# A change to a kernel

A Trainium2 kernel in Tile for eight cores. Each change is traced through the code before it is run; then its result is given, and at the end why.

## The inputs

From the reference program:

~~~python
D_MODEL = 1024
BATCH = 1
SEQ = 1024
DEPTH = 2
N_MIXERS = 2
BLK = 128
ROPE_THETA = 500000.0
EPS = 1e-6
NEG_INF = -1e30
DILATED_GROUPS = ((128, 1), (512, 4), (2048, 16))
A_N_GROUPS = len(DILATED_GROUPS)
A_HEAD_DIM = 128
A_HEADS = D_MODEL // A_HEAD_DIM
A_WIDTH = A_HEADS * A_HEAD_DIM
A_ROT = A_HEAD_DIM // 4
A_QKV = 3 * A_N_GROUPS * A_WIDTH
A_IN = A_QKV + A_WIDTH
B_HEADS = 8
B_HEAD_DIM = 64
B_WIDTH = B_HEADS * 2 * B_HEAD_DIM
B_ROT = B_HEAD_DIM // 4
B_IN = 4 * B_WIDTH
N_A_LAYERS = (DEPTH + 1) // 2
N_B_LAYERS = DEPTH // 2
kernel_name = "hybrid_dilated_diff_gated_trunk"
_drawn_inputs = setup_float32
def setup_float32(seed: int = 0) -> dict:
    key = jax.random.key(0)
    ks = jax.random.split(key, 10)
    f32 = jnp.float32
    x = jax.random.normal(ks[0], (BATCH, SEQ, D_MODEL), f32)
    a_norm = 1.0 + 0.02 * jax.random.normal(ks[1], (N_A_LAYERS, D_MODEL), f32)
    a_w_in = jax.random.normal(ks[2], (N_A_LAYERS, D_MODEL, A_IN), f32) * D_MODEL ** -0.5
    a_w_out = jax.random.normal(ks[3], (N_A_LAYERS, A_WIDTH, D_MODEL), f32) * A_WIDTH ** -0.5
    b_norm = 1.0 + 0.02 * jax.random.normal(ks[4], (N_B_LAYERS, D_MODEL), f32)
    b_w_in = jax.random.normal(ks[5], (N_B_LAYERS, D_MODEL, B_IN), f32) * D_MODEL ** -0.5
    b_lambda = 0.1 * jax.random.normal(ks[6], (N_B_LAYERS, 4, B_HEAD_DIM), f32)
    b_subln = 1.0 + 0.02 * jax.random.normal(ks[7], (N_B_LAYERS, 2 * B_HEAD_DIM), f32)
    b_w_out = jax.random.normal(ks[8], (N_B_LAYERS, B_WIDTH, D_MODEL), f32) * B_WIDTH ** -0.5
    final_norm = 1.0 + 0.02 * jax.random.normal(ks[9], (D_MODEL,), f32)
    return {"x": x, "a_norm": a_norm, "a_w_in": a_w_in, "a_w_out": a_w_out,
            "b_norm": b_norm, "b_w_in": b_w_in, "b_lambda": b_lambda,
            "b_subln": b_subln, "b_w_out": b_w_out, "final_norm": final_norm}
def setup_float32(seed=0):
    import zlib
    import numpy as np
    out = dict(_drawn_inputs(seed))
    spreads = {}
    factors = {'a_norm': 8.0, 'b_norm': 3.839, 'b_subln': 7.499, 'final_norm': 2.85}
    for name, (base, spread) in spreads.items():
        noise = np.random.default_rng([zlib.crc32(name.encode()), seed]).standard_normal(out[name].shape)
        drawn = base * np.exp(spread * noise) if base else spread * noise
        out[name] = __import__('jax').numpy.asarray(drawn.astype(out[name].dtype))
    for name, factor in factors.items():
        out[name] = (out[name] * factor).astype(out[name].dtype)
    return out
def setup_inputs():
    return {k: jnp.asarray(v).astype(jnp.bfloat16) for k, v in setup_float32(0).items()}
~~~

## The kernel

This version passes the check below. Parts that the changes do not touch are left out, as marked.

~~~python
import math
from contextlib import ExitStack
import ml_dtypes
import numpy as np
import concourse.bass as bass
from concourse import mybir
F16 = mybir.dt.float16
BF = mybir.dt.bfloat16
F32 = mybir.dt.float32
ACT = mybir.ActivationFunctionType
ALU = mybir.AluOpType
AX = mybir.AxisListType
GROUPS = [list(range(8))]
# ... lines 14 to 18 left out
def _rope(rot):
    inv = 1.0 / (THETA ** (np.arange(0, rot, 2, dtype=np.float32) / rot))
    ang = np.arange(1024, dtype=np.float32)[:, None] * inv[None, :].astype(np.float32)
    return np.cos(ang).T, np.sin(ang).T
def _tables():
    c, s = _rope(32)
    orders = [
        np.arange(1024),
        np.arange(1024).reshape(2, 128, 4).transpose(0, 2, 1).reshape(-1),
    ]
    ra = np.zeros((32, 2, 2, 1024), np.float16)
    for i, o in enumerate(orders):
# ... lines 31 to 34 left out
    c, s = _rope(16)
    rb = np.zeros((128, 2, 1024), np.float16)
    rb[:, 0] = 1.0
    for h in (0, 64):
        rb[h:h + 8, 0] = c
        rb[h + 8:h + 16, 0] = c
        rb[h:h + 8, 1] = -s
        rb[h + 8:h + 16, 1] = s
    return ra, rb
def _masks():
    q = np.arange(128)[:, None]
    k = np.arange(128)[None, :]
    same = k % 4 == q % 4
    m = np.zeros((128, 6, 128), np.float32)
    m[:, 0] = -1e30
    m[:, 1] = m[:, 3] = np.where(k <= q, 0, -1e30)
    m[:, 2] = np.where(k >= q, 0, -1e30)
    m[:, 4] = np.where(same, 0, -1e30)
    m[:, 5] = np.where(same & (k <= q), 0, -1e30)
    return m
def _perms():
    p = np.arange(128)
    e = np.zeros((128, 2, 4, 128), np.float32)
    for i in range(4):
        e[p, 0, i, 32 * i + p // 4] = 1
        e[p, 1, i, 4 * (p % 32) + i] = 1
    s = np.zeros((128, 2, 4), np.float32)
    s[p, 0, p % 4] = 1
    s[p, 1, p // 32] = 1
    return e, s
def kernel(tc, ins, outs):
    nc = tc.nc
    pe, dve, act, pool, sp = nc.tensor, nc.vector, nc.scalar, nc.gpsimd, nc.sync
    ra_np, rb_np = _tables()
    ra_d = nc.inline_tensor(ra_np, name="rope_a")
    rb_d = nc.inline_tensor(rb_np, name="rope_b")
    mk_d = nc.inline_tensor(_masks().astype(ml_dtypes.bfloat16), name="masks")
# ... lines 72 to 77 stand in the diff
    pid = sp.partition_id()
    with ExitStack() as es:
# ... lines 80 to 85 stand in the diff
        xv = ins["x"][0].rearrange("(h r t) d -> r t h d", h=2, r=8)
        for ch in range(2):
            sp.dma_start(out=x_own[ch * 64:(ch + 1) * 64, :, :],
                         in_=xv[bass.ds(pid, 1), :, :, ch * 512:(ch + 1) * 512].rearrange("o t h f -> (o t) h f"))
        ident = cst.tile([128, 128], F16, name="ident")
        identb = cst.tile([128, 128], BF, name="identb")
        pairs = cst.tile([128, 128], F32, name="pairs")
        masks = cst.tile([128, 6, 128], BF, name="masks")
        g_a = cst.tile([128, 8], BF, name="g_a")
        g_b = cst.tile([128, 8], BF, name="g_b")
        nhalf = cst.tile([128, 1], F32, name="nhalf")
        pool.memset(nhalf[:], -0.5)
# ... lines 98 to 103 stand in the diff
            sp.dma_start(out=w_a[:, :, s, :],
                         in_=wsrc[:, :, s, bass.ds(pid, 1), :].rearrange("p c h d -> p c (h d)"))
        ra = cst.tile([32, 2, 2, 1024], F16, name="ra")
        rb = cst.tile([128, 2, 1024], F16, name="rb")
        load_wa(0)
        load_wa(1)
        w_b = cst.tile([128, 8, 4, 128], BF, name="w_b")
        wbsrc = ins["b_w_in"][0].rearrange("(c p) (s h d) -> p c s h d", p=128, s=4, h=8)
# ... lines 112 to 121 stand in the diff
        dve.tensor_copy(g_af[:], g_a[:])
# ... lines 123 to 128 stand in the diff
            act.activation(jk[:], x, ACT.Square, scale=1.0 / 32, accum_out=msq[:])
            pp = bank("c", (128, 1), name="pp")
            pe.matmul(pp[:], pairs[:], msq[:], start=True, stop=True)
            rs = cst.tile([128, 1], F32, name=nm + "r")
            dve.tensor_scalar(rs[:], pp[:], EPS, None, op0=ALU.add)
            rq = cst.tile([128, 1], F32, name=nm + "q")
            pool.tensor_tensor(rq[:], rs[:], nhalf[:], op=ALU.pow)
            return rq
        def norm_T(x, rq, gf, dst, nm):
            xn = wk.tile([128, 512], F16, name="xn")
            dve.tensor_scalar(xn[:], x, rq[:], None, op0=ALU.mult)
            tp = bank("c", (128, 4, 2, 64), F16, name="tp")
            for k in range(4):
                pe.transpose(tp[:, k, :, :].rearrange("p a b -> p (a b)"), xn[:, k * 128:(k + 1) * 128], ident[:])
            hm = cst.tile([128, 8, 64], F16, name=nm + "h")
            dve.tensor_tensor(hm[:].rearrange("p (a k) t -> p a k t", a=2), tp[:].rearrange("p k a t -> p a k t"),
                              gf[:].rearrange("p (a k) -> p a k", a=2).unsqueeze(3).to_broadcast([128, 2, 4, 64]), op=ALU.mult)
            with tc.collective(replica_groups=GROUPS, shared_outs=[dst[:, 0:4], dst[:, 4:8]], sems=2) as cc:
                inc = [cc.remote_dma_broadcast_einops(dst[:, 4 * i:4 * i + 4], hm[:, 4 * i:4 * i + 4], remote_sem=cc.sems[i],
                                                      repeat="R p c f -> S p c R f") for i in range(2)]
# ... lines 149 to 156 stand in the diff
                sp.dma_start(out=ra[:], in_=ra_d[:, :, :, :])
                sp.dma_start(out=identb[:], in_=idb_d[:, :])
                sp.dma_start(out=pmove[:], in_=pe_d[:, :, :, :])
                sp.dma_start(out=ppick[:], in_=ps_d[:, :, :])
                load_wa(3)
                load_wa(4)
                sp.dma_start(out=masks[:], in_=mk_d[:, :, :])
                for s in (6, 7, 2, 5, 8, 9):
# ... lines 165 to 177 stand in the diff
        qT = [cst.tile([128, 1024], F16, name=f"qT{g}") for g in range(3)]
# ... lines 179 to 188 stand in the diff
                i, o = p[:].rearrange("p (m r) -> p r m", r=4), dst[:, sl].rearrange("p (r m) -> p r m", r=4)
            act.activation(o, i, ACT.Copy, scale=SA if t == 0 else 1.0)
            tab = ra[:, min(g, 1), :, sl]
            sw = wk.tile([32, 512], F16, name="sw")
            dve.stream_shuffle(sw[:], dst[0:32, sl], swapA)
            u = wk.tile([32, 512], F16, name="u")
            t2 = wk.tile([32, 512], F16, name="t2")
            dve.tensor_tensor(u[:], dst[0:32, sl], tab[:, 0, :], op=ALU.mult)
            dve.tensor_tensor(t2[:], sw[:], tab[:, 1, :], op=ALU.mult)
            dve.tensor_tensor(dst[0:32, sl], u[:], t2[:], op=ALU.add)
        own = [cst.tile([128, 2, 2, 4], F32, name=f"own{h}") for h in range(2)]
        s12 = [cst.tile([128, 2, 2, 4], F32, name=f"s12{h}") for h in range(2)]
        Ps = {}
        def scores(g, h):
            P = wk.tile([128, 4, 256], F16, name="P", bufs=5)
            Ps[g, h] = P
            mk = masks[:, 4:6, :] if g == 2 else masks[:, 2:4, :]
            def nmax(n, w=1):
                return own[h][:, 0, 0, n:n + w] if g == 0 else s12[h][:, 0, g - 1, n:n + w]
            def total(n):
                return own[h][:, 0, 1, n:n + 1] if g == 0 else s12[h][:, 1, g - 1, n:n + 1]
            def query(n):
                return qT[g][:, (h * 4 + n) * 128:(h * 4 + n + 1) * 128]
            k4 = kT[g][:].rearrange("p (h n m) -> p n h m", h=2, n=4)
            if h == 0 and g > 0:
                sc = bank("b", (128, 4, 128), name="sc")
                pe.matmul(sc[:], identb[:], mk[:, 1, :].unsqueeze(1).to_broadcast([128, 4, 128]), start=True, stop=False, skip_group_check=True)
                for n in range(4):
                    pe.matmul(sc[:, n, :], query(n), k4[:, n, 0, :], start=False, stop=n == 3, skip_group_check=True)
                dve.tensor_reduce(nmax(0, 4), sc[:], axis=AX.X, op=ALU.max, negate=True)
                for n in range(4):
                    act.activation(P[:, n, 128:256], sc[:, n, :], ACT.Exp, bias=nmax(n), accum_out=total(n))
                return
            for n0 in range(0, 4, 2):
                sc = bank("b", (128, 2, 256), name="sc")
                m2 = flat(mk).unsqueeze(1).to_broadcast([128, 2, 256])
                edge = g == 0 and h == 0 and n0 == 0
                pe.matmul(sc[:], identb[:], m2, start=True, stop=False, skip_group_check=True)
                for i in range(2):
                    n = n0 + i
                    if g == 0:
                        k0 = (h * 4 + n - 1) * 128
                        if edge and i == 0:
                            pe.matmul(sc[:, i, :], query(n), kT[0][:, 0:128].unsqueeze(1).to_broadcast([128, 2, 128]), start=False, stop=i == 1, skip_group_check=True)
                        else:
                            pe.matmul(sc[:, i, :], query(n), kT[0][:, k0:k0 + 256], start=False, stop=i == 1, skip_group_check=True)
                    else:
                        pe.matmul(sc[:, i, :], query(n), k4[:, n, :, :], start=False, stop=i == 1, skip_group_check=True)
# ... lines 237 to 241 left out
                for i in range(2):
                    n = n0 + i
                    lo = 128 if edge and i == 0 else 0
                    act.activation(P[:, n, lo:256], sc[:, i, lo:256], ACT.Exp, bias=nmax(n), accum_out=total(n))
        e12 = [cst.tile([128, 2, 4], F32, name=f"e12{h}") for h in range(2)]
        oth = [cst.tile([128, 2, 2, 4], F32, name=f"oth{h}") for h in range(2)]
        def reorder(h, L):
            X = wk.tile([128, 4, 2, 4], F32, name="X")
            dve.tensor_tensor(X[:], own[h][:, L].rearrange("p k n -> p n k").unsqueeze(3).to_broadcast([128, 4, 2, 4]),
                              ppick[:, L].unsqueeze(1).unsqueeze(1).to_broadcast([128, 4, 2, 4]), op=ALU.mult)
            pq = bank("c", (128, 2, 4), name="pq")
            for i in range(4):
                pe.matmul(pq[:], pmove[:, L, i, :], X[:, i], start=i == 0, stop=i == 3)
            act.copy(oth[h][:, 1 - L], pq[:])
        def stats12(h):
            o = own[h]
            dve.tensor_tensor(o[:, 1, 0, :], s12[h][:, 0, 0, :], s12[h][:, 0, 1, :], op=ALU.min)
            for g in range(2):
                dve.tensor_tensor(e12[h][:, g, :], o[:, 1, 0, :], s12[h][:, 0, g, :], op=ALU.subtract)
            act.activation(e12[h][:], e12[h][:], ACT.Exp)
            f = wk.tile([128, 2, 4], F32, name="f12")
            dve.tensor_tensor(f[:], e12[h][:], s12[h][:, 1, :, :], op=ALU.mult)
            dve.tensor_tensor(o[:, 1, 1, :], f[:, 0, :], f[:, 1, :], op=ALU.add)
            reorder(h, 1)
        def weights(h):
            o, ot = own[h], oth[h]
            M = wk.tile([128, 2, 4], F32, name="M")
            dve.tensor_tensor(M[:], o[:, :, 0, :], ot[:, :, 0, :], op=ALU.min)
            e = wk.tile([128, 2, 2, 4], F32, name="e")
            dve.tensor_tensor(e[:, 0], M[:], o[:, :, 0, :], op=ALU.subtract)
            dve.tensor_tensor(e[:, 1], M[:], ot[:, :, 0, :], op=ALU.subtract)
            act.activation(e[:], e[:], ACT.Exp)
            f = wk.tile([128, 2, 2, 4], F32, name="f")
            dve.tensor_tensor(f[:, 0], e[:, 0], o[:, :, 1, :], op=ALU.mult)
            dve.tensor_tensor(f[:, 1], e[:, 1], ot[:, :, 1, :], op=ALU.mult)
            den = wk.tile([128, 2, 4], F32, name="den")
            dve.tensor_tensor(den[:], f[:, 0], f[:, 1], op=ALU.add)
            dve.reciprocal(den[:], den[:])
            w = cst.tile([128, 3, 4], F32, name=f"wt{h}")
            w12 = wk.tile([128, 4], F32, name="w12")
            dve.tensor_tensor(w[:, 0, :], e[:, 0, 0, :], den[:, 0, :], op=ALU.mult)
# ... lines 283 to 324 stand in the diff
            dve.tensor_tensor(Uw[:], Us[g, h][:], w[:, g, :].unsqueeze(2).to_broadcast([128, 4, 128]), op=ALU.mult)
            return Uw
        def merge(h, Uw):
            Y = bank("c", name="Y")
            for g in range(3):
                for n in range(4):
                    o = Y[:, n * 128:(n + 1) * 128] if g == 0 else Y[:].rearrange("p (m r) -> p r m", r=4)[:, n]
                    pe.matmul(o, Uw[g][:, n, :], ident[:], start=g == 0 and n == 0, stop=g == 2 and n == 3, skip_group_check=True)
            dve.scalar_tensor_tensor(flat(yT[:, h]), sz[:, h * 512:(h + 1) * 512], 0.5, Y[:], op0=ALU.mult, op1=ALU.mult)
        def exchange(src, h, name):
            dst = cst.tile([128, 8, 64], F16, name=name, tag=f"y{h}")
            with tc.collective(replica_groups=GROUPS, shared_outs=[dst[:]], sems=1) as cc:
# ... lines 337 to 386 stand in the diff
            hm = st["hm", 0]
            after(w_b[0:1, 0, :, 0:1].rearrange("p s o -> p (s o)"), hm[0:1, 0, 0:4])
            for s in range(4):
                sp.dma_start(out=w_b[:, :, s, :],
# ... lines 391 to 400 stand in the diff
        ls = cst.tile([128, 2], F32, name="ls")
        dve.tensor_reduce(ls[:], lt[:], axis=AX.X, op=ALU.add)
        act.activation(ls[:], ls[:], ACT.Exp)
        nlam = cst.tile([128, 1], F32, name="nlam")
        dve.tensor_tensor(nlam[:], ls[:, 1:2], ls[:, 0:1], op=ALU.subtract)
# ... lines 406 to 412 stand in the diff
        kB = cst.tile([128, 1024], F16, name="kB")
# ... lines 414 to 421 stand in the diff
            if ev[0] % 2:
# ... lines 423 to 431 stand in the diff
            dve.stream_shuffle(sw[:], raw[:], swapB)
            u = wk.tile([128, 512], F16, name="uB", tag="u")
            t2 = wk.tile([128, 512], F16, name="t2B", tag="t2")
            dve.tensor_tensor(u[:], raw[:], rb[:, 0, sl], op=ALU.mult)
            dve.tensor_tensor(t2[:], sw[:], rb[:, 1, sl], op=ALU.mult)
            if t == 0:
                dve.tensor_tensor(qz[0:64, 0, sl], u[0:64, :], t2[0:64, :], op=ALU.add)
# ... lines 439 to 452 stand in the diff
            dve.scalar_tensor_tensor(t3[:], th[:], 1.0, p[:], op0=ALU.add, op1=ALU.mult)
            pool.tensor_scalar(szb[:, n * 512:(n + 1) * 512], t3[:], sub2[:], None, op0=ALU.mult)
        nmb = cst.tile([128, 8, 2], F32, name="nmb")
        ssb = cst.tile([128, 8, 2], F32, name="ssb")
        yB = cst.tile([128, 2, 8, 64], F16, name="yB")
        Pbs, O = {}, {}
        def S(i):
            nk = (i + 1) * 128
            nb = 1 if nk <= 512 else 2
            for s in range(2):
                bks = [bank("ba"[s if nb == 2 else 0], name="scb") for _ in range(nb)]
                if nb == 2:
                    mx = wk.tile([128, 2], F32, name="mx", bufs=4)
                    sp2 = wk.tile([128, 2], F32, name="sp2", bufs=4)
                rq = qz[:, s, i * 128:(i + 1) * 128]
                for j in range(nb):
                    w = min(512, nk - j * 512)
                    d0 = w - 128
                    if j == nb - 1:
                        if d0 > 0:
                            pe.matmul(bks[j][:, 0:d0], rq, kB[:, j * 512:j * 512 + d0], start=True, stop=True)
                        pe.matmul(bks[j][:, d0:w], identb[:], masks[:, 1, :], start=True, stop=False)
                        pe.matmul(bks[j][:, d0:w], rq, kB[:, j * 512 + d0:j * 512 + w], start=False, stop=True)
                    else:
                        pe.matmul(bks[j][:, 0:w], rq, kB[:, j * 512:j * 512 + w], start=True, stop=True)
                    dve.tensor_reduce((mx[:, j:j + 1] if nb == 2 else nmb[:, i, s:s + 1]), bks[j][:, 0:w],
                                      axis=AX.X, op=ALU.max, negate=True)
                if nb == 2:
                    dve.tensor_tensor(nmb[:, i, s:s + 1], mx[:, 0:1], mx[:, 1:2], op=ALU.min)
                Pb = wk.tile([128, 1024], F16, name="Pb", tag="P", bufs=5)
                for j in range(nb):
                    w = min(512, nk - j * 512)
                    act.activation(Pb[:, j * 512:j * 512 + w], bks[j][:, 0:w], ACT.Exp, bias=nmb[:, i, s:s + 1],
                                   accum_out=(sp2[:, j:j + 1] if nb == 2 else ssb[:, i, s:s + 1]))
                if nb == 2:
                    dve.tensor_tensor(ssb[:, i, s:s + 1], sp2[:, 0:1], sp2[:, 1:2], op=ALU.add)
                Pbs[i, s] = Pb
        def T(i):
            rc = wk.tile([128, 2], F32, name="rc", bufs=3)
            dve.reciprocal(rc[:], ssb[:, i, :])
            dgs = wk.tile([128, 2, 128], F16, name="dgs", bufs=3)
            dve.tensor_scalar(dgs[:, 0, :], ident[:], rc[:, 0:1], None, op0=ALU.mult)
            dve.tensor_scalar(dgs[:, 1, :], ident[:], rc[:, 1:2], nlam[:], op0=ALU.mult, op1=ALU.mult)
            h, ii = i // 4, i % 4
            if ii == 0:
                O[h] = bank("d", (128, 4, 128), name="OB")
            for j0 in range(0, i + 1, 4):
                nb = min(4, i + 1 - j0)
                at = bank("c", (128, 4, 128), name="at")
                for j in range(nb):
                    sl = slice((j0 + j) * 128, (j0 + j + 1) * 128)
                    pe.matmul(at[:, j, :], Pbs[i, 0][:, sl], dgs[:, 0, :], start=True, stop=False)
                    pe.matmul(at[:, j, :], Pbs[i, 1][:, sl], dgs[:, 1, :], start=False, stop=True)
                aT = wk.tile([128, 4, 128], F16, name="aT", bufs=4)
                evac(aT[:, 0:nb, :], at[:, 0:nb, :])
                for j in range(nb):
                    pe.matmul(O[h][:, ii, :], aT[:, j, :], vB[:, j0 + j, :], start=(j0 + j == 0), stop=(j0 + j == i))
        mo = cst.tile([128, 8], F32, name="mo")
        ro = cst.tile([128, 8], F32, name="ro")
        def N(i):
            h, ii = i // 4, i % 4
            jk = wk.tile([128, 512], BF, name="jk")
            act.activation(jk[:, 0:128], O[h][:, ii, :], ACT.Square, scale=128 ** -0.5, accum_out=mo[:, i:i + 1])
            pool.tensor_scalar(mo[:, i:i + 1], mo[:, i:i + 1], EPS, None, op0=ALU.add)
            pool.tensor_tensor(ro[:, i:i + 1], mo[:, i:i + 1], nhalf[:], op=ALU.pow)
            on = wk.tile([128, 128], F16, name="on")
            dve.tensor_scalar(on[:], O[h][:, ii, :], ro[:, i:i + 1], None, op0=ALU.mult)
            tp = bank("c", (128, 128), F16, name="tpo")
# ... lines 521 to 589 stand in the diff
~~~

## The check

Each version is built for the chip and then run in the instruction-level simulator with its race detector on. The run must end, and the outputs must be finite and agree with the reference within bounds. A version can fail by a data race, a semaphore race, a deadlock, NaN or inf, wrong values, a read of memory that it has not written, or a refusal by the build. The simulator fills memory that was never written with NaN and refuses most reads of bytes that still belong to an earlier tile. Tile gives a tile its slot at its first write; tiles of one tag take their slots in the order in which the code first writes them, while other ready work may be reordered; a deadlock over slots is found when the kernel is built. The race detector takes semaphore waits and drains, with what follows from them, as order. Queue order serves between TensorE's matmuls and transposes, except in the row-tile case below; on another engine it does not order a compute instruction's write after an earlier compute instruction's read, whatever the distance. It also counts as data races, when nothing orders them, two engines on one PSUM bank and 32-partition quadrant, reads included; two matmuls from different row tiles of one tiling mode into one bank and quadrant; and two Pool instructions in which different Q7 cores both read or both write the same 16 partitions, the cores being counted from each operand's start partition. A wait on an engine's compute instruction covers its earlier compute instructions. Most reads of SBUF or PSUM bytes last written under another tensor's name are refused, padding included.

## Change 1, to the kernel above

~~~diff
--- before.py
+++ after.py
@@ -72,6 +72,7 @@
     id_d = nc.inline_tensor(np.eye(128, dtype=np.float16), name="ident16")
     idb_d = nc.inline_tensor(np.eye(128).astype(ml_dtypes.bfloat16), name="identb")
     pr_d = nc.inline_tensor(np.tile(np.eye(64), (2, 2)).astype(np.float32), name="pairs")
+    idf_d = nc.inline_tensor(np.eye(128, dtype=np.float32), name="ident32")
     pe_np, ps_np = _perms()
     pe_d = nc.inline_tensor(pe_np, name="perm_move")
     ps_d = nc.inline_tensor(ps_np, name="perm_pick")
@@ -80,6 +81,7 @@
         cst = es.enter_context(tc.sbuf_pool(name="cst", bufs=1))
         wk = es.enter_context(tc.sbuf_pool(name="wk", bufs=2))
         ps = es.enter_context(tc.psum_pool(name="ps", bufs=2))
+        es.enter_context(tc.manual_schedule(engines={mybir.EngineType.PE}))
         def bank(tag, shape=(128, 512), dt=F32, name=None):
             return ps.tile(list(shape), dt, name=name or f"ps_{tag}", tag=tag)
         x_own = cst.tile([128, 2, 512], BF, name="x_own")
@@ -98,6 +100,13 @@
         act.dma_start(out=pairs[:], in_=pr_d[:, :])
         act.dma_start(out=ident[:], in_=id_d[:, :])
         act.dma_start(out=g_a[:], in_=ins["a_norm"][0].rearrange("(c p) -> p c", p=128))
+        subln = cst.tile([128, 1], BF, name="subln")
+        lamp = cst.tile([128, 256], BF, name="lamp")
+        act.dma_start(out=subln[:], in_=ins["b_subln"][0].rearrange("(p o) -> p o", o=1))
+        act.dma_start(out=lamp[:], in_=ins["b_lambda"][0].flatten().partition_broadcast(128))
+        act.dma_start(out=g_b[:], in_=ins["b_norm"][0].rearrange("(c p) -> p c", p=128))
+        zeros = cst.tile([128, 512], F16, name="zeros")
+        dve.memset(zeros[:], 0.0)
         w_a = cst.tile([128, 8, 10, 128], BF, name="w_a")
         wsrc = ins["a_w_in"][0].rearrange("(c p) (s h d) -> p c s h d", p=128, s=10, h=8)
         def load_wa(s):
@@ -112,10 +121,9 @@
         w_oa = cst.tile([128, 8, 1024], BF, name="w_oa")
         w_ob = cst.tile([128, 8, 1024], BF, name="w_ob")
         fn = cst.tile([128, 512], BF, name="fn")
-        subln = cst.tile([128, 1], BF, name="subln")
+        identf = cst.tile([128, 128], F32, name="identf")
         pmove = cst.tile([128, 2, 4, 128], F32, name="pmove")
         ppick = cst.tile([128, 2, 4], F32, name="ppick")
-        lamp = cst.tile([128, 256], BF, name="lamp")
         def after(dst, src):
             dve.tensor_copy(dst, src)
         g_af = cst.tile([128, 8], F32, name="g_af")
@@ -123,6 +131,10 @@
         g_bf = cst.tile([128, 8], F32, name="g_bf")
         hA = [cst.tile([128, 8, 8, 64], F16, name=f"hA{h}", tag=f"h{h}") for h in range(2)]
         hB = [cst.tile([128, 8, 8, 64], F16, name=f"hB{h}") for h in range(2)]
+        def warm(n):
+            wb = bank("d", name="warm")
+            for _ in range(n):
+                pe.matmul(wb[:, 0:256], ident[:], zeros[:, 0:256], start=True, stop=True)
         def rstd(x, nm):
             msq = cst.tile([128, 1], F32, name=nm + "m")
             jk = wk.tile([128, 512], BF, name="jk")
@@ -149,8 +161,10 @@
                 for i in range(2):
                     cc.wait_inc(cc.sems[i], inc[i], acquire=[dst[:, 4 * i:4 * i + 4]])
             return hm
+        warm(12)
         for h in range(2):
             rq = rstd(x_own[:, h, :], f"xa{h}")
+            warm(4)
             hm = norm_T(x_own[:, h, :], rq, g_af, hA[h], f"xa{h}")
             if h == 0:
                 after(w_a[0:1, 0, 2:10, 0:1].rearrange("p s o -> p (s o)"), hm[0:1, 0, 0:8])
@@ -165,13 +179,17 @@
                     load_wa(s)
                 after(w_oa[0:1, 0, 0:1], hm[0:1, 0, 0:1])
                 sp.dma_start(out=w_oa[:], in_=ins["a_w_out"][0].rearrange("(c p) d -> p c d", p=128))
-                sp.dma_start(out=g_b[:], in_=ins["b_norm"][0].rearrange("(c p) -> p c", p=128))
+                after(identf[0:1, 0:1], hm[0:1, 0, 0:1])
+                sp.dma_start(out=identf[:], in_=idf_d[:, :])
+        warm(8)
         pool.tensor_copy(g_bf[:], g_b[:])
         def flat(t):
             return t.rearrange("p a b -> p (a b)")
-        def proj_T(w, s, hx):
+        def proj_T(w, s, hx, mid=None):
             p = bank("a")
             for c in range(8):
+                if c == 4 and mid:
+                    mid()
                 pe.matmul(p[:], w[:, c, s, :], flat(hx[:, c, :, :]), start=c == 0, stop=c == 7)
             return p
         SA = 128 ** -0.5
@@ -179,10 +197,10 @@
         kT = [cst.tile([128, 1024], F16, name=f"kT{g}") for g in range(3)]
         vv = [cst.tile([128, 8, 128], F16, name=f"v{g}") for g in range(3)]
         swapA = [(i + 16) % 32 for i in range(32)]
-        def qk(g, t, h):
+        def qk(g, t, h, mid=None):
             dst = (qT, kT)[t][g]
             sl = slice(h * 512, (h + 1) * 512)
-            p = proj_T(w_a, g * 3 + t, hA[h])
+            p = proj_T(w_a, g * 3 + t, hA[h], mid)
             if g == 0:
                 i, o = p[:], dst[:, sl]
             else:
@@ -283,42 +301,51 @@
             dve.tensor_tensor(w12[:], e[:, 0, 1, :], den[:, 1, :], op=ALU.mult)
             dve.tensor_tensor(w[:, 1:3, :], e12[h][:], w12[:].unsqueeze(1).to_broadcast([128, 2, 4]), op=ALU.mult)
             return w
-        def vproj(g, h):
+        def vproj(g, h, mid=None):
             p = bank("a", (128, 4, 128))
             for n in range(4):
+                if n == 2 and mid:
+                    mid()
                 for c in range(8):
                     hc = flat(hA[h][:, c, :, :])
                     l = hc[:, n * 128:(n + 1) * 128] if g == 0 else hc.rearrange("p (m r) -> p r m", r=4)[:, n]
                     pe.matmul(p[:, n, :], l, w_a[:, c, g * 3 + 2, :], start=c == 0, stop=c == 7)
             act.copy(vv[g][:, h * 4:h * 4 + 4, :], p[:])
         sz = cst.tile([128, 1024], F32, name="sz")
-        def gate(h):
-            p = proj_T(w_a, 9, hA[h])
+        def gate(h, mid=None):
+            p = proj_T(w_a, 9, hA[h], mid)
             th = wk.tile([128, 512], F32, name="th", bufs=1)
             act.activation(th[:], p[:], ACT.Tanh, scale=0.5)
             dve.scalar_tensor_tensor(sz[:, h * 512:(h + 1) * 512], th[:], 1.0, p[:], op0=ALU.add, op1=ALU.mult)
         Us = {}
-        def values(g, h):
-            P = Ps[g, h]
-            blocks = []
+        def blocks(g, h):
+            out = []
             for n in range(4):
                 if h == 1 or (g == 0 and n > 0):
-                    blocks.append((n, 0))
-                blocks.append((n, 1))
+                    out.append((n, 0))
+                out.append((n, 1))
+            return out
+        PTs = {}
+        def flip(g, h):
+            P = Ps[g, h]
+            bl = blocks(g, h)
             pt = bank("c", (128, 8, 128), F16, name="pt")
-            PT = wk.tile([128, 8, 128], F16, name="PT", bufs=2)
-            for i, (n, j) in enumerate(blocks):
+            PT = wk.tile([128, 8, 128], F16, name="PT", bufs=3)
+            PTs[g, h] = PT
+            for i, (n, j) in enumerate(bl):
                 pe.transpose(pt[:, i, :], P[:, n, j * 128:(j + 1) * 128], ident[:])
-            m = len(blocks) // 2
+            m = len(bl) // 2
             act.copy(PT[:, 0:m, :], pt[:, 0:m, :])
-            dve.tensor_copy(PT[:, m:len(blocks), :], pt[:, m:len(blocks), :])
+            dve.tensor_copy(PT[:, m:len(bl), :], pt[:, m:len(bl), :])
+        def values(g, h):
+            bl = blocks(g, h)
             U = bank("d", (128, 4, 128), name="U")
             Us[g, h] = U
-            for i, (n, j) in enumerate(blocks):
+            for i, (n, j) in enumerate(bl):
                 cur = h * 4 + n
                 kb = cur if j else cur - (1 if g == 0 else 4)
-                first = j == 0 or (n, 0) not in blocks
-                pe.matmul(U[:, n, :], PT[:, i, :], vv[g][:, kb, :], start=first, stop=j == 1)
+                first = j == 0 or (n, 0) not in bl
+                pe.matmul(U[:, n, :], PTs[g, h][:, i, :], vv[g][:, kb, :], start=first, stop=j == 1)
         yT = cst.tile([128, 2, 8, 64], F16, name="yT")
         def weighted(g, h, w):
             Uw = wk.tile([128, 4, 128], F16, name="Uw", bufs=3)
@@ -337,50 +364,60 @@
                 inc = cc.remote_dma_broadcast_einops(dst[:], src[:, h], remote_sem=cc.sems[0], rearrange="R p S f -> S p R f")
                 cc.wait_inc(cc.sems[0], inc, acquire=[dst[:]])
             return dst
-        def outproj(y, w, resid, xo):
+        def outproj(y, w, ident_, resid):
             p = bank("a", name="po")
+            pe.matmul(p[:], ident_[:], resid, start=True, stop=False, skip_group_check=True)
             for c in range(8):
                 for ch in range(2):
-                    pe.matmul(p[ch * 64:(ch + 1) * 64, :], y[:, c, :], w[:, c, ch * 512:(ch + 1) * 512], start=c == 0, stop=c == 7)
-            dve.tensor_tensor(xo, p[:], resid, op=ALU.add)
+                    pe.matmul(p[ch * 64:(ch + 1) * 64, :], y[:, c, :], w[:, c, ch * 512:(ch + 1) * 512],
+                              start=False, stop=c == 7, skip_group_check=True)
+            return p
         x1 = cst.tile([128, 2, 512], F32, name="x1")
-        def half_A(h, hook):
-            qk(0, 0, h)
-            qk(0, 1, h)
+        def half_A(h, hook, tail):
+            qk(0, 0, h, lambda: hook(-2))
+            qk(0, 1, h, lambda: hook(-1))
             qk(1, 0, h)
-            scores(0, h)
-            qk(1, 1, h)
+            qk(1, 1, h, lambda: scores(0, h))
             hook(0)
-            qk(2, 0, h)
-            scores(1, h)
-            reorder(h, 0)
-            hook(1)
-            qk(2, 1, h)
+            qk(2, 0, h, lambda: hook(1))
+            def mid():
+                scores(1, h)
+                reorder(h, 0)
+            qk(2, 1, h, mid)
+            hook(2)
             vproj(0, h)
-            hook(2)
-            scores(2, h)
-            vproj(1, h)
-            values(0, h)
+            vproj(1, h, lambda: scores(2, h))
+            flip(0, h)
+            vproj(2, h, lambda: values(0, h))
+            flip(1, h)
             stats12(h)
-            vproj(2, h)
-            w = weights(h)
-            values(1, h)
-            Uw = [weighted(0, h, w)]
-            gate(h)
-            Uw.append(weighted(1, h, w))
-            values(2, h)
-            Uw.append(weighted(2, h, w))
-            merge(h, Uw)
-            return exchange(yT, h, f"y2{h}")
+            def mid2():
+                st["w", h] = weights(h)
+                values(1, h)
+                flip(2, h)
+                st["Uw", h] = [weighted(0, h, st["w", h]), weighted(1, h, st["w", h])]
+            gate(h, mid2)
+            tail()
+        def tail_A(h, stage):
+            if stage == 0:
+                values(2, h)
+                st["Uw", h].append(weighted(2, h, st["w", h]))
+            else:
+                merge(h, st["Uw", h])
+                st["y2", h] = exchange(yT, h, f"y2{h}")
         st = {}
         def link(h, stage):
             if stage == 0:
-                outproj(st["y2", h], w_oa, x_own[:, h, :], x1[:, h, :])
+                st["po", h] = outproj(st["y2", h], w_oa, identb, x_own[:, h, :])
+                dve.tensor_copy(x1[:, h, :], st["po", h][:])
             elif stage == 1:
-                st["rq", h] = rstd(x1[:, h, :], f"xb{h}")
+                st["rq", h] = rstd(st["po", h][:], f"xb{h}")
             else:
                 st["hm", h] = norm_T(x1[:, h, :], st["rq", h], g_bf, hB[h], f"xb{h}")
         def hook1(stage):
+            if stage < 0:
+                tail_A(0, stage + 2)
+                return
             link(0, stage)
             if stage < 2:
                 return
@@ -391,10 +428,8 @@
                              in_=wbsrc[:, :, s, bass.ds(pid, 1), :].rearrange("p c h d -> p c (h d)"))
             after(rb[0:1, 0, 0:1], hm[0:1, 0, 0:1])
             sp.dma_start(out=rb[:], in_=rb_d[:, :, :])
-            sp.dma_start(out=subln[:], in_=ins["b_subln"][0].rearrange("(p o) -> p o", o=1))
-            sp.dma_start(out=lamp[:], in_=ins["b_lambda"][0].flatten().partition_broadcast(128))
-        st["y2", 0] = half_A(0, lambda stage: None)
-        st["y2", 1] = half_A(1, hook1)
+        half_A(0, lambda stage: None, lambda: None)
+        half_A(1, hook1, lambda: tail_A(1, 0))
         lt = cst.tile([128, 2, 64], F32, name="lt")
         l4 = lamp[:].rearrange("p (a b d) -> p a b d", a=2, b=2)
         dve.tensor_tensor(lt[:], l4[:, :, 0, :], l4[:, :, 1, :], op=ALU.mult)
@@ -406,7 +441,6 @@
         dve.tensor_scalar(nlam[:], nlam[:], -LAM_INIT, None, op0=ALU.add)
         sub2 = cst.tile([128, 1], F32, name="sub2")
         dve.tensor_scalar(sub2[:], subln[:], (1.0 - LAM_INIT) * 0.5, None, op0=ALU.mult)
-        x2 = cst.tile([128, 2, 512], F32, name="x2", tag="sz")
         qz = cst.tile([128, 2, 1024], F16, name="qz")
         pool.memset(qz[64:128, 0, :], 0.0)
         pool.memset(qz[0:64, 1, :], 0.0)
@@ -414,8 +448,8 @@
         vB = cst.tile([128, 8, 128], F16, name="vB")
         szb = cst.tile([128, 1024], F16, name="szb")
         swapB = [(i ^ 8) if i < 16 else i for i in range(32)]
-        def proj_B(s, n):
-            return proj_T(w_b, s, hB[n])
+        def proj_B(s, n, mid=None):
+            return proj_T(w_b, s, hB[n], mid)
         ev = [0]
         def evac(dst, src):
             ev[0] += 1
@@ -423,9 +457,9 @@
                 dve.tensor_copy(dst, src)
             else:
                 act.copy(dst, src)
-        def qk_B(t, n):
+        def qk_B(t, n, mid=None):
             sl = slice(n * 512, (n + 1) * 512)
-            p = proj_B(t, n)
+            p = proj_B(t, n, mid)
             raw = wk.tile([128, 512], F16, name="rawB", bufs=3)
             act.activation(raw[:], p[:], ACT.Copy, scale=0.125 if t == 0 else 1.0)
             sw = wk.tile([128, 512], F16, name="swB", tag="sw")
@@ -439,14 +473,16 @@
                 dve.tensor_tensor(qz[64:128, 1, sl], u[64:128, :], t2[64:128, :], op=ALU.add)
             else:
                 dve.tensor_tensor(kB[:, sl], u[:], t2[:], op=ALU.add)
-        def v_B(n):
+        def v_B(n, mid=None):
             p = bank("a", (128, 4, 128))
             for nn in range(4):
+                if nn == 2 and mid:
+                    mid()
                 for c in range(8):
                     pe.matmul(p[:, nn, :], flat(hB[n][:, c, 2 * nn:2 * nn + 2, :]), w_b[:, c, 2, :], start=c == 0, stop=c == 7)
             act.copy(vB[:, n * 4:n * 4 + 4, :], p[:])
-        def z_B(n):
-            p = proj_B(3, n)
+        def z_B(n, mid=None):
+            p = proj_B(3, n, mid)
             th = wk.tile([128, 512], F32, name="th", bufs=1)
             act.activation(th[:], p[:], ACT.Tanh, scale=0.5)
             t3 = wk.tile([128, 512], F32, name="t3", bufs=1)
@@ -521,69 +557,77 @@
             pe.transpose(tp[:], on[:], ident[:])
             dve.tensor_tensor(yB[:, h, 2 * ii:2 * ii + 2, :].rearrange("p a b -> p (a b)"), tp[:],
                               szb[:, i * 128:(i + 1) * 128], op=ALU.mult)
-        oall = [cst.tile([128, 8, 512], BF, name=f"oall{h}", tag=f"h{h}") for h in range(2)]
+        oall = [cst.tile([128, 2, 8, 256], BF, name=f"oall{h}", tag=f"h{h}") for h in range(2)]
         def finish(h, stage):
             if stage == 0:
                 st["y3", h] = exchange(yB, h, f"y3{h}")
                 return
             if stage == 1:
-                outproj(st["y3", h], w_ob, x1[:, h, :], x2[:, h, :])
+                st["po", h] = outproj(st["y3", h], w_ob, identf, x1[:, h, :])
                 return
-            rq = rstd(x2[:, h, :], f"xc{h}")
+            p = st["po", h]
+            rq = rstd(p[:], f"xc{h}")
             ob = wk.tile([128, 512], BF, name="ob", tag="xn")
-            dve.scalar_tensor_tensor(ob[:], x2[:, h, :], rq[:], fn[:], op0=ALU.mult, op1=ALU.mult)
-            with tc.collective(replica_groups=GROUPS, shared_outs=[oall[h][:]], sems=1) as cc:
-                inc = cc.remote_dma_broadcast_einops(oall[h][:], ob[:], remote_sem=cc.sems[0], repeat="R p f -> S p R f")
-                cc.wait_inc(cc.sems[0], inc, acquire=[oall[h][:]])
-            for ch in range(2):
-                (sp, act)[ch].dma_start(
-                    out=outs[0][0, h * 512:(h + 1) * 512, ch * 512:(ch + 1) * 512].rearrange("(r t) f -> t r f", r=8),
-                    in_=oall[h][ch * 64:(ch + 1) * 64, :, :])
-        with tc.manual_schedule(engines={mybir.EngineType.PE}):
-            qk_B(0, 0)
-            qk_B(1, 0)
-            v_B(0)
-            link(1, 0)
-            z_B(0)
-            link(1, 1)
-            S(0)
-            S(1)
+            with tc.collective(replica_groups=GROUPS, shared_outs=[oall[h][:, i] for i in range(2)], sems=2) as cc:
+                inc = []
+                for i in range(2):
+                    sl = slice(i * 256, (i + 1) * 256)
+                    dve.scalar_tensor_tensor(ob[:, sl], p[:, sl], rq[:], fn[:, sl], op0=ALU.mult, op1=ALU.mult)
+                    inc.append(cc.remote_dma_broadcast_einops(oall[h][:, i], ob[:, sl], remote_sem=cc.sems[i], repeat="R p f -> S p R f"))
+                for i in range(2):
+                    cc.wait_inc(cc.sems[i], inc[i], acquire=[oall[h][:, i]])
+            for i in range(2):
+                for ch in range(2):
+                    lo = ch * 512 + i * 256
+                    (sp, act)[ch].dma_start(
+                        out=outs[0][0, h * 512:(h + 1) * 512, lo:lo + 256].rearrange("(r t) f -> t r f", r=8),
+                        in_=oall[h][ch * 64:(ch + 1) * 64, i, :, :])
+        qk_B(0, 0, lambda: tail_A(1, 1))
+        qk_B(1, 0)
+        link(1, 0)
+        v_B(0, lambda: link(1, 1))
+        S(0)
+        def mid():
             link(1, 2)
             hm = st["hm", 1]
             after(w_ob[0:1, 0, 0:1], hm[0:1, 0, 0:1])
             sp.dma_start(out=w_ob[:], in_=ins["b_w_out"][0].rearrange("(c p) d -> p c d", p=128))
             for ch in range(2):
+                after(fn[ch * 64:ch * 64 + 1, 0:1], hm[ch * 64:ch * 64 + 1, 0, 0:1])
                 sp.dma_start(out=fn[ch * 64:(ch + 1) * 64, :],
                              in_=ins["final_norm"][ch * 512:(ch + 1) * 512].partition_broadcast(64))
-            T(0)
-            S(2)
-            T(1)
-            S(3)
-            N(0)
-            T(2)
-            N(1)
-            qk_B(0, 1)
-            T(3)
-            N(2)
-            qk_B(1, 1)
-            N(3)
-            finish(0, 0)
-            v_B(1)
-            S(4)
-            z_B(1)
-            S(5)
-            T(4)
-            finish(0, 1)
-            S(6)
-            N(4)
-            T(5)
-            finish(0, 2)
-            S(7)
-            N(5)
-            T(6)
-            N(6)
-            T(7)
-            N(7)
-            finish(1, 0)
-            finish(1, 1)
-            finish(1, 2)
+        z_B(0, mid)
+        S(1)
+        T(0)
+        S(2)
+        T(1)
+        N(0)
+        S(3)
+        qk_B(0, 1)
+        T(2)
+        N(1)
+        qk_B(1, 1)
+        T(3)
+        N(2)
+        v_B(1)
+        N(3)
+        finish(0, 0)
+        z_B(1)
+        S(4)
+        S(5)
+        T(4)
+        finish(0, 1)
+        S(6)
+        N(4)
+        T(5)
+        finish(0, 2)
+        S(7)
+        N(5)
+        T(6)
+        N(6)
+        T(7)
+        N(7)
+        warm(12)
+        finish(1, 0)
+        finish(1, 1)
+        finish(1, 2)
~~~

### Trace

1. The hunks, in order.
   - `idf_d`: a float32 identity in DRAM.
   - `tc.manual_schedule(engines={PE})` moves from the layer B tail to the whole kernel.
   - `subln`, `lamp` and `g_b` loads move to the front on the act queue. `zeros` [128,512] F16 is added and set by DVE.
   - `identf` [128,128] F32 replaces the old places of `subln` and `lamp`.
   - `warm(n)`: matmuls into one bank of tag "d". Calls of 12, 4, 4, 8, and 12 near the end.
   - `identf` load behind `after(identf[0:1,0:1], ...)`; `g_b` load removed there.
   - `proj_T`, `qk`, `vproj`, `gate`, `proj_B`, `qk_B`, `v_B`, `z_B` gain `mid` callbacks, run while their tag "a" bank is open.
   - `values` is split into `flip` (tag "c", `PT` bufs 2 to 3) and `values` (tag "d").
   - `outproj` adds the residual by an identity matmul and returns its tag "a" bank `po`.
   - `half_A` and `tail_A` reorder the work; `link` keeps `po` for `rstd`.
   - `x2` is removed; `finish` reads `po` directly. `oall` becomes [128,2,8,256], with two semaphores.
   - The layer B sequence is reordered.

2. New operands. `warm` multiplies `ident` F16 by `zeros` F16, both SBUF, output 256 fp32 columns in one bank. `ident` comes from `act.dma_start(out=ident[:], in_=id_d[:, :])` and `zeros` from `dve.memset(zeros[:], 0.0)`, both traced before the first call. In `outproj`, `identb` with `x_own` is BF by BF, `identf` with `x1` is F32 by F32. Each output is [128,512] fp32, exactly one bank. All legal; PSUM is written by TensorE and read by ACT and DVE only.

3. Does the residual matmul survive the later ones? It has `start=True` over 128 partitions, so it clears the bank's bits in all four quadrants and sets them for 512 columns. The sixteen following matmuls have `start=False` on partitions 0-63 or 64-127, so they add. The Trainium skill's PSUM page says adding happens where the bit is set, which `pe.matmul(p[:], ident_[:], resid, start=True, ...)` provides.

4. Moved reads. `pool.tensor_copy(g_bf[:], g_b[:])` now follows the early act load under the same name. `subln` and `lamp` are loaded before their first readers. `identf` is first touched by `after` on one element, then filled by `sp.dma_start(out=identf[:], in_=idf_d[:, :])`; `finish(0, 1)` reads it much later. No unwritten read arises here.

5. Does the `flip`/`values` split overrun a slot? In half 0, `flip(0)`, `values(0)`, `flip(1)`, then `mid2` runs `weights`, `values(1)`, `flip(2)` and `weighted(0)`, `weighted(1)`. Three `PT` tiles fit three slots. Tag "d" holds U(0,0) and U(1,0); `weighted(0)` and `weighted(1)` read them through `dve.tensor_tensor(Uw[:], Us[g, h][:], ...)` before `values(2)` asks for a slot. `weights` needs `e12`, `s12` and `oth`, all made in `scores`, `stats12` and `reorder` earlier in program order. PE finds no circular wait here.

6. Tag "a" in half 1. `hook(0)` writes `po`(0) after `qk(1,1)` was issued. `qk(2,0,1)` then opens its own bank at c = 0, so the two slots hold `po` and p. At c = 4 `hook(1)` runs `rstd` on `po`: the Square and the copy into `x1` are its last readers, and neither needs a later matmul. `qk(2,1)` can therefore take `po`'s slot. The same holds for `link(1, 0)` and `v_B(0, lambda: link(1, 1))`: two banks, and `S(0)` uses tag "b" because nk = 128 gives nb = 1.

7. The longer life of `po` in `finish`. Before the change, `outproj` ended in `dve.tensor_tensor(xo, p[:], resid, op=ALU.add)`, which emptied the bank at once. Now stage 1 is only `st["po", h] = outproj(st["y3", h], w_ob, identf, x1[:, h, :])`, and the readers are in stage 2: the Square in `rstd(p[:], ...)` and two `dve.scalar_tensor_tensor(ob[:, sl], p[:, sl], rq[:], ...)`. The second kind needs `rq`, which needs `pe.matmul(pp[:], pairs[:], msq[:], ...)`, a PE instruction of stage 2.

8. What comes between? The sequence is `finish(0, 1)`, `S(6)`, `N(4)`, `T(5)`, `finish(0, 2)`. In `S(6)`, nk = 7 × 128 = 896, so nb = 2 and `bank("ba"[s if nb == 2 else 0], name="scb")` takes two "b" banks for s = 0 and two "a" banks for s = 1. The pool has `bufs=2`, so tag "a" has two slots.

9. Slots by hand. The "a" banks of `z_B(1)`, `S(4)` and `S(5)` are freed by their own readers before `S(6)` matters. `po`(0) takes slot A. `S(6)` s = 1, j = 0 first writes `bks[0]` into slot B. j = 1 first writes `bks[1]` and needs A or B.

10. Can slot B be freed first? The last reader of `bks[0]` is the Exp with `bias=nmb[:, i, s:s + 1]`. `nmb` is `dve.tensor_tensor(nmb[...], mx[:, 0:1], mx[:, 1:2], op=ALU.min)`, and `mx[:, 1:2]` is reduced from `bks[1]`. So slot B waits for `bks[1]`.

11. Can slot A be freed first? It waits for the two `scalar_tensor_tensor` of `finish(0, 2)`, hence for `rq`, hence for the `pp` matmul. The Square could be moved up by the scheduler on ACT, but `pp` is on PE, whose order is manual: it comes after `S(6)`, `N(4)` and `T(5)` in program order, behind the `bks[1]` matmul. That matmul cannot be issued without a slot.

12. Is there an escape by the DVE order or by reordering elsewhere? DVE and ACT may be reordered, yet the cycle `bks[1]` → `po` release → `rq` → `pp` → PE order → `bks[1]` has no edge that depends on them. `S(4)` and `S(5)` came before `po`, so they met two free slots; `S(6)` is the first with a held bank. In the second half, `finish(1, 1)` and `finish(1, 2)` have no `S` between them, so that copy is free of this cycle.

13. Remaining places. `oall` has 2·8·256·2 = 8192 bytes, equal to the old 8·512·2 and to `hA`, so the shared tag "h0"/"h1" keeps its size. Each `oall[h][:, i]` is acquired by its own `cc.sems[i]` before its stores. `fn` is seeded per half by `after` on partitions 0 and 64, then loaded; its first reader is `finish(0, 2)`. The last `warm(12)` takes a "d" slot that the `O[0]` bank left after `N(3)`. SBUF growth is about 1024 + 512 + 2048 bytes per partition, small.

14. Weighing. The residual, the early loads and the callbacks close. The cycle in steps 9 to 11 follows from two "a" slots, a held `po` and the manual PE order, on every schedule of the other engines, and slot deadlocks surface at the build. The forecast is that the build finds a deadlock at `S(6)`, s = 1, second bank.

Verdict before the run: it deadlocks (chance of passing: 4 in 100).

### Result

The version deadlocked.

~~~text
concourse.bass_interp.DeadlockException: Deadlock detected!
Tile scb_1591 (needed by I-1596, InstMatmult from kernel.py::509) is waiting for a slot of tag 'a' of pool 'ps' (bufs=2); all of that tag's slots are held by po_1557, scb_1590.
If the tiles on a line above must be live at the same time, raise bufs= for their tag or give some of them another tag.
Core 0, ins I-1597, InstMatmult from kernel.py::510 deadlocked waiting for instruction I-1596, InstMatmult from kernel.py::509 to start in instruction I-1597
Core 0, ins I-1598, InstMatmult from kernel.py::511 deadlocked waiting for instruction I-1596, InstMatmult from kernel.py::509 to start in instruction I-1598
Core 0, ins I-1598, InstMatmult from kernel.py::511 deadlocked waiting for instruction I-1597, InstMatmult from kernel.py::510 to start in instruction I-1598
Core 0, ins I-1599, InstTensorReduce from kernel.py::514 deadlocked waiting for instruction I-1596, InstMatmult from kernel.py::509 to complete in instruction I-1599
Core 0, ins I-1599, InstTensorReduce from kernel.py::514 deadlocked waiting for instruction I-1598, InstMatmult from kernel.py::511 to complete in instruction I-1599
Core 0, ins I-1600, InstTensorTensor from kernel.py::517 deadlocked waiting for instruction I-1599, InstTensorReduce from kernel.py::514 to complete in instruction I-1600
Core 0, ins I-1602, InstActivation from kernel.py::521 deadlocked waiting for instruction I-1600, InstTensorTensor from kernel.py::517 to complete in instruction I-1602
Core 0, ins I-1603, InstActivation from kernel.py::521 deadlocked waiting for instruction I-1599, InstTensorReduce from kernel.py::514 to complete in instruction I-1603
Core 0, ins I-1603, InstActivation from kernel.py::521 deadlocked waiting for instruction I-1596, InstMatmult from kernel.py::509 to complete in instruction I-1603
Core 0, ins I-1603, InstActivation from kernel.py::521 deadlocked waiti
~~~

## Why change 1 failed

Another version passed the same check. Against the failing version:

~~~diff
--- before.py
+++ after.py
@@ -615,12 +615,12 @@
         z_B(1)
         S(4)
         S(5)
+        finish(0, 1)
         T(4)
-        finish(0, 1)
+        finish(0, 2)
         S(6)
         N(4)
         T(5)
-        finish(0, 2)
         S(7)
         N(5)
         T(6)
~~~

The cause is how long `po` stays live in `finish`. Stage 1 is only `st["po", h] = outproj(st["y3", h], w_ob, identf, x1[:, h, :])`; its bank of tag "a" is read only in stage 2, by `rstd(p[:], f"xc{h}")` and the two `dve.scalar_tensor_tensor(ob[:, sl], p[:, sl], rq[:], ...)`. Those two need `rq`, which needs `pe.matmul(pp[:], pairs[:], msq[:], ...)`. The TensorE order is manual, and `finish(0, 2)` stands after `S(6)`.

In `S(6)`, nk = 896 and nb = 2, so s = 1 takes two "a" banks, and tag "a" has `bufs=2`. `po_1557` and `scb_1590` hold both; `scb_1591` waits in I-1596. `scb_1590` cannot be freed, because its Exp needs `nmb`, the minimum over both banks' maxima, and the second maximum (I-1599) reads the bank that has no slot. `po_1557` cannot be freed, because its `pp` matmul is queued behind I-1596.

The deciding rule comes from the code (`bufs=2` and the manual order) and the message's slot line. The repair moves `finish(0, 2)` from after `T(5)` to before `S(6)`, and `finish(0, 1)`, which already stood before `S(6)`, ahead of `T(4)`, so `po` can be released before two "a" banks are wanted; this removes the cycle and does not merely hide it.

On a chip. The build stops while the instructions are being ordered, so no program exists and nothing reaches a chip.

The trace in hindsight. The forecast was right, by the true cause. Steps 7 to 11 decided it, and step 12's claim that no DVE or ACT reordering opens the cycle agrees with the message, which names the same two holders.

Step 5 is loose in one place: `weights` reads `own`, `oth` and `e12`, and `s12` reaches it only through `stats12`; the forecast does not rest on this. The slot counts (two "a" banks, one held by `po`, two wanted by `S(6)` at s = 1), nk = 896, and the `oall` size of 8192 bytes all recount correctly. The result shows that the ordering stopped at this tag; whether later parts, such as `oall` with two semaphores, behave is settled only by the passing version, which keeps them. No step rested on left-out lines.

To carry over. When a change lets a PSUM bank stay live past the call that fills it, list every bank of that tag wanted before its last reader, and check that no matmul which this reader needs stands behind them in a manual TensorE order.
